# Transformer layer with two gated feed-forwards around sparse and stick-breaking attention

A Trainium2 kernel in Tile, and a series of changes to it. Each change is traced through the code, then its result is given.

The kernel keeps the 256 by 2048 activations in eight `xr` tiles and runs a gated feed-forward, a mixing block with two kinds of attention, and a second gated feed-forward on them. `linear` streams weights from DRAM through the four `raw` slots, `split` breaks each tile into a high and a low float32r part on ScalarE and VectorE, and three TensorE matmuls per step and token tile accumulate into the `acc` banks of PSUM. Side work such as norms, rotary angles and attention is written as generators in `lanes`. `linear` calls `pump()` after every k step but the last, which is 15 times for 16 steps, and each call moves every generator to its next yield, so the place of an instruction in program order follows from counting yields. Tile derives the waits from reads and writes of tiles in that order, and a tile's slot passes on once all accessors of the earlier holder are done.

## The inputs

The reference program's inputs, by name, type and shape:

~~~text
x: float32 [1, 256, 2048]
positions: int32 [1, 256]
ffn1_norm: float32 [1, 2048]
ffn1_w_gate: float32 [1, 2048, 5632]
ffn1_w_up: float32 [1, 2048, 5632]
ffn1_w_down: float32 [1, 5632, 2048]
mix_norm: float32 [1, 2048]
w_in: float32 [1, 2048, 5656]
nsa_q_norm: float32 [1, 128]
nsa_k_cmp_norm: float32 [1, 128]
nsa_k_slc_norm: float32 [1, 128]
nsa_k_win_norm: float32 [1, 128]
cmp_k_pos: float32 [1, 32, 128]
cmp_k_w1: float32 [1, 4096, 256]
cmp_k_w2: float32 [1, 256, 128]
cmp_v_pos: float32 [1, 32, 128]
cmp_v_w1: float32 [1, 4096, 256]
cmp_v_w2: float32 [1, 256, 128]
nsa_out_norm: float32 [1, 8, 128]
sb_out_norm: float32 [1, 8, 128]
w_out: float32 [1, 2048, 2048]
ffn2_norm: float32 [1, 2048]
ffn2_w_gate: float32 [1, 2048, 5632]
ffn2_w_up: float32 [1, 2048, 5632]
ffn2_w_down: float32 [1, 5632, 2048]
~~~

## The kernel

This version passes the check below.

~~~python
import math
from contextlib import ExitStack
import concourse.bass as bass
import concourse.tile as tile
from concourse import mybir
from concourse._compat import with_exitstack
from concourse.masks import make_identity
F32 = mybir.dt.float32
F32R = mybir.dt.float32r
BF16 = mybir.dt.bfloat16
I32 = mybir.dt.int32
AF = mybir.ActivationFunctionType
ALU = mybir.AluOpType
AX = mybir.AxisListType
PSUM = bass.MemoryType.PSUM
P = 128
D_MODEL = 2048
SEQ = 256
NT = SEQ // P
KD = D_MODEL // P
HD = 128
D_FF = 5632
CH = 512
NCH = D_FF // CH
FF_PARTS = [(0, 6), (6, 11)]
CMP_BLOCK = 32
CMP_STRIDE = 16
CMP_HIDDEN = 256
N_CMP = 15
EPS = 1e-6
NEG = -1e30
SCALE = HD ** -0.5
MAGIC = 12582912.0
PI = math.pi
TWO_PI_1 = 6.28125
TWO_PI_2 = 0.0019350051879882812
TWO_PI_3 = 2.0 * math.pi - TWO_PI_1 - TWO_PI_2
@with_exitstack
def hybrid_layer(ctx: ExitStack, tc: tile.TileContext, d: dict, out: bass.AP):
    nc = tc.nc
    cpool = ctx.enter_context(tc.tile_pool(name="cpool", bufs=1))
    wpool = ctx.enter_context(tc.tile_pool(name="wpool", bufs=4))
    xpool = ctx.enter_context(tc.tile_pool(name="xpool", bufs=1))
    spool = ctx.enter_context(tc.tile_pool(name="spool", bufs=2))
    psum = ctx.enter_context(tc.tile_pool(name="psum", bufs=4, space=PSUM))
    def acc(name):
        return psum.tile([P, CH], F32, tag="acc", name=name)
    def misc(name):
        return psum.tile([P, CH], F32, tag="misc", name=name)
    xr = [[xpool.tile([P, CH], F32, tag=f"xr{t}_{c}", name=f"xr{t}_{c}") for c in range(4)] for t in range(NT)]
    def load_x(c):
        for t in range(NT):
            nc.sync.dma_start(xr[t][c], d["x"][t * P:(t + 1) * P, c * CH:(c + 1) * CH])
    load_x(0)
    gains = cpool.tile([P, 4, KD], F32, tag="gains", name="gains")
    nc.scalar.dma_start(gains, d["gains"])
    nc.scalar.preload_act_table_set("silu_and_others")
    ident = cpool.tile([P, P], F32, tag="ident", name="ident")
    make_identity(nc, ident)
    ident_bf = cpool.tile([P, P], BF16, tag="identb", name="ident_bf")
    nc.vector.tensor_copy(ident_bf, ident)
    mask_a = cpool.tile([P, 4, P], BF16, tag="mask_a", name="mask_a")
    nc.gpsimd.memset(mask_a, 0.0)
    nc.gpsimd.affine_select(out=mask_a, in_=mask_a, pattern=[[0, 4], [-1, P]], compare_op=ALU.is_ge,
                            fill=NEG, base=0, channel_multiplier=1)
    mask_b = cpool.tile([P, 2, 2, P], BF16, tag="mask_b", name="mask_b")
    nc.gpsimd.memset(mask_b[:, :, 0, :], 0.0)
    nc.vector.tensor_copy(mask_b[:, :, 1, :], mask_a[:, 0:2, :])
    mask_c = cpool.tile([P, NT, 4, 16], BF16, tag="mask_c", name="mask_c")
    nc.gpsimd.memset(mask_c, 0.0)
    for t in range(NT):
        nc.gpsimd.affine_select(out=mask_c[:, t], in_=mask_c[:, t], pattern=[[0, 4], [-CMP_STRIDE, 16]],
                                compare_op=ALU.is_ge, fill=NEG, base=t * P - (CMP_BLOCK - 1),
                                channel_multiplier=1)
    nc.gpsimd.affine_select(out=mask_c[:, 0], in_=mask_c[:, 0], pattern=[[0, 4], [0, 16]], compare_op=ALU.is_ge,
                            fill=0.0, base=-(CMP_BLOCK - 1), channel_multiplier=1)
    cvalid = cpool.tile([P, 1], F32, tag="cvalid", name="cvalid")
    nc.gpsimd.memset(cvalid, 1.0)
    nc.gpsimd.affine_select(out=cvalid, in_=cvalid, pattern=[[0, 1]], compare_op=ALU.is_ge, fill=0.0,
                            base=-(CMP_BLOCK - 1), channel_multiplier=1)
    mask_s = cpool.tile([P, 3, P], BF16, tag="mask_s", name="mask_s")
    nc.gpsimd.memset(mask_s, 0.0)
    for i in (0, 2):
        nc.gpsimd.affine_select(out=mask_s[:, i, :], in_=mask_s[:, i, :], pattern=[[1, P]],
                                compare_op=ALU.is_ge, fill=NEG, base=-1, channel_multiplier=-1)
    usuf = cpool.tile([P, P], F32, tag="usuf", name="usuf")
    nc.gpsimd.memset(usuf, -1.0)
    nc.gpsimd.affine_select(out=usuf, in_=usuf, pattern=[[-1, P]], compare_op=ALU.is_ge, fill=0.0,
                            base=0, channel_multiplier=1)
    nones = cpool.tile([P, P], F32, tag="nones", name="nones")
    nc.gpsimd.memset(nones, -1.0)
    sel4 = cpool.tile([P, 32], F32, tag="sel4", name="sel4")
    for j in range(4):
        nc.vector.tensor_copy(sel4[32 * j:32 * j + 32, :], ident[32 * j:32 * j + 32, 32 * j:32 * j + 32])
    eps_c = cpool.tile([P, 1], F32, tag="eps", name="eps_c")
    nc.vector.memset(eps_c, EPS)
    def rsqrt_mean(ssq, n, count, act, tag):
        rows = ssq.shape[0]
        y = spool.tile([P, n], F32, tag=f"{tag}_y{n}", name=f"{tag}_y")[:rows]
        xm = spool.tile([P, n], F32, tag=f"rs_x{n}", name="rs_x")[:rows]
        t = spool.tile([P, n], F32, tag=f"rs_t{n}", name="rs_t")[:rows]
        xh = spool.tile([P, n], F32, tag=f"rs_h{n}", name="rs_h")[:rows]
        if act:
            nc.scalar.activation(xm, ssq, AF.Ln, bias=eps_c[:rows], scale=1.0 / count)
            nc.scalar.activation(y, xm, AF.Exp, scale=-0.5)
            nc.vector.tensor_scalar(xh, ssq, -0.5 / count, -0.5 * EPS, op0=ALU.mult, op1=ALU.add)
            rounds = 1
        else:
            ti = spool.tile([P, n], I32, tag=f"rs_i{n}", name="rs_i")[:rows]
            nc.vector.tensor_scalar(xm, ssq, 1.0 / count, EPS, op0=ALU.mult, op1=ALU.add)
            nc.vector.tensor_scalar(ti, xm.bitcast(I32), 1, None, op0=ALU.logical_shift_right)
            nc.vector.tensor_scalar(y.bitcast(I32), ti, -1, 0x5F3759DF, op0=ALU.mult, op1=ALU.add)
            nc.vector.tensor_scalar(xh, xm, -0.5, None, op0=ALU.mult)
            rounds = 4
        for _ in range(rounds):
            nc.vector.tensor_tensor(t, y, y, op=ALU.mult)
            nc.vector.tensor_tensor(t, t, xh, op=ALU.mult)
            nc.vector.scalar_tensor_tensor(y, t, 1.5, y, op0=ALU.add, op1=ALU.mult)
        return y
    def split(hi, lo, src):
        nc.scalar.copy(hi, src)
        nc.vector.tensor_tensor(lo, src, hi.bitcast(F32), op=ALU.subtract)
    def split_gain(hi, lo, src, gain):
        nc.scalar.activation(hi, src, AF.Copy, scale=gain)
        nc.vector.scalar_tensor_tensor(lo, src, gain, hi.bitcast(F32), op0=ALU.mult, op1=ALU.subtract)
    KT = 2
    lanes = []
    def spawn(gen):
        lanes.append(gen)
        step(gen)
    def step(gen):
        if next(gen, True):
            lanes.remove(gen)
    def pump():
        for gen in list(lanes):
            step(gen)
    def pump_until(cond):
        while not cond():
            pump()
    def wait(n):
        for _ in range(n):
            yield False
    def until(cond):
        while not cond():
            yield False
    def linear(w, k0, kn, c0, n, lhs, name):
        po = [acc(f"{name}_{t}") for t in range(NT)]
        wv = w.rearrange("(k p) n -> p k n", p=P)
        for ka in range(0, kn, KT):
            kb = min(KT, kn - ka)
            raw = wpool.tile([P, KT, CH], F32, tag="raw", name="w_raw")
            nc.sync.dma_start(raw[:, :kb, :n], wv[:, k0 + ka:k0 + ka + kb, c0:c0 + n])
            load_early(ka)
            for kc in range(0, kb, 2):
                kd = min(2, kb - kc)
                whi = wpool.tile([P, 2, CH], F32R, tag="whi", name="w_hi")
                wlo = wpool.tile([P, 2, CH], F32R, tag="wlo", name="w_lo")
                split(whi[:, :kd, :n], wlo[:, :kd, :n], raw[:, kc:kc + kd, :n])
                for j in range(kd):
                    k = ka + kc + j
                    for t in range(NT):
                        xhi, xlo = lhs(k, t)
                        s, e = k == 0, k == kn - 1
                        nc.tensor.matmul(po[t][:, :n], xhi, whi[:, j, :n], start=s, stop=False)
                        nc.tensor.matmul(po[t][:, :n], xhi, wlo[:, j, :n], start=False, stop=False)
                        nc.tensor.matmul(po[t][:, :n], xlo, whi[:, j, :n], start=False, stop=e)
                    if k < kn - 1:
                        pump()
        return po
    class Stage:
        def __init__(self, gain):
            self.gain = gain
            self.hi = [xpool.tile([P, 2, SEQ], F32R, tag=f"xhi{i}", name=f"xhi{i}") for i in range(KD // 2)]
            self.lo = [xpool.tile([P, 2, SEQ], F32R, tag=f"xlo{i}", name=f"xlo{i}") for i in range(KD // 2)]
            self.ssq = spool.tile([P, NT, 4], F32, tag="ssq", name="ssq")
            self.done = 0
        def square(self, c):
            for t in range(NT):
                sq = spool.tile([P, CH], F32, tag="sq", bufs=1, name="sq")
                nc.scalar.activation(sq, xr[t][c], AF.Square, accum_out=self.ssq[:, t, c:c + 1])
        def group(self, gi):
            c = gi // 2
            pt = misc("xt")
            for j in range(2):
                o = ((2 * gi + j) % 4) * P
                for t in range(NT):
                    nc.tensor.transpose(pt[:, j * SEQ + t * P:j * SEQ + (t + 1) * P], xr[t][c][:, o:o + P], ident)
            for j in range(2):
                k = 2 * gi + j
                split_gain(self.hi[gi][:, j], self.lo[gi][:, j], pt[:, j * SEQ:(j + 1) * SEQ],
                           gains[:, self.gain, k:k + 1])
            self.done = gi + 1
        def chunk(self, c):
            yield from wait(2)
            self.group(2 * c)
            yield False
            self.group(2 * c + 1)
            self.square(c)
            if c == 3:
                yield from wait(2)
                self.finish()
        def finish(self):
            s = spool.tile([P, NT], F32, tag="ssum", name="ssum")
            nc.vector.tensor_reduce(s, self.ssq, axis=AX.X, op=ALU.add)
            self.r = rsqrt_mean(s, NT, D_MODEL, False, "row")
        def lhs(self, k, t):
            while self.done <= k // 2:
                pump()
            return (self.hi[k // 2][:, k % 2, t * P:(t + 1) * P], self.lo[k // 2][:, k % 2, t * P:(t + 1) * P])
    def ffn(st, wg, wu, wd, after):
        with tc.tile_pool(name="gpool", bufs=1) as gpool:
            ghi, glo = {}, {}
            def to_gT(slot, sg):
                yield from wait(2)
                hi = gpool.tile([P, 4, SEQ], F32R, tag=f"ghi{slot}", name="ghi")
                lo = gpool.tile([P, 4, SEQ], F32R, tag=f"glo{slot}", name="glo")
                for i in range(2):
                    pt = misc("gt")
                    for j in range(2):
                        for t in range(NT):
                            nc.tensor.transpose(pt[:, j * SEQ + t * P:j * SEQ + (t + 1) * P],
                                                sg[t][:, (2 * i + j) * P:(2 * i + j + 1) * P], ident)
                    split(hi[:, 2 * i:2 * i + 2].rearrange("p a b -> p (a b)"),
                          lo[:, 2 * i:2 * i + 2].rearrange("p a b -> p (a b)"), pt)
                    yield False
                ghi[slot], glo[slot] = hi, lo
            def glhs(k, t):
                while k // 4 not in ghi:
                    pump()
                return ghi[k // 4][:, k % 4, t * P:(t + 1) * P], glo[k // 4][:, k % 4, t * P:(t + 1) * P]
            for pi, (c0, c1) in enumerate(FF_PARTS):
                ghi.clear()
                glo.clear()
                for c in range(c0, c1):
                    pg = linear(wg, 0, KD, c * CH, CH, st.lhs, "gate")
                    sg = []
                    for t in range(NT):
                        s = gpool.tile([P, CH], F32, tag=f"silu{t}", name="silu")
                        nc.scalar.activation(s, pg[t], AF.Silu, scale=st.r[:, t:t + 1])
                        sg.append(s)
                    pu = linear(wu, 0, KD, c * CH, CH, st.lhs, "up")
                    for t in range(NT):
                        nc.vector.scalar_tensor_tensor(sg[t], pu[t], st.r[:, t:t + 1], sg[t], op0=ALU.mult, op1=ALU.mult)
                    spawn(to_gT(c - c0, sg))
                for c in range(4):
                    pd = linear(wd, c0 * 4, (c1 - c0) * 4, c * CH, CH, glhs, "down")
                    for t in range(NT):
                        nc.vector.scalar_tensor_tensor(xr[t][c], pd[t], 0.5, xr[t][c], op0=ALU.mult, op1=ALU.add)
                    if pi == len(FF_PARTS) - 1:
                        after(c)
    st1 = Stage(0)
    def bg_start():
        for gi in range(2):
            st1.group(gi)
        for gi in range(2, 8):
            yield False
            yield False
            st1.group(gi)
        for c in range(4):
            st1.square(c)
        st1.finish()
        nc.scalar.dma_start(pos_i, d["positions"])
        nc.scalar.dma_start(invf, d["inv_freq"].partition_broadcast(P))
        yield from wait(16)
        rotary_angles()
    out_gain = gains[:, 3]
    pos_i = cpool.tile([P, NT], I32, tag="pos_i", name="pos_i")
    invf = cpool.tile([P, 64], F32, tag="invf", name="invf")
    cs = cpool.tile([P, NT, 64], F32, tag="cos", name="cos_t")
    sn = cpool.tile([P, NT, 64], F32, tag="sin", name="sin_t")
    def rotary_angles():
        pos_f = cpool.tile([P, NT], F32, tag="pos_f", name="pos_f")
        nc.vector.tensor_copy(pos_f, pos_i)
        rot = spool.tile([P, 4, NT, 64], F32, tag="sq", bufs=1, name="rot")
        ang, kk, tt = rot[:, 0], rot[:, 1], rot[:, 2]
        for t in range(NT):
            nc.vector.tensor_scalar(ang[:, t], invf, pos_f[:, t:t + 1], None, op0=ALU.mult)
        nc.vector.tensor_scalar(kk, ang, 1.0 / (2.0 * PI), MAGIC, op0=ALU.mult, op1=ALU.add)
        nc.vector.tensor_scalar(kk, kk, MAGIC, None, op0=ALU.subtract)
        for part in (TWO_PI_1, TWO_PI_2, TWO_PI_3):
            nc.vector.scalar_tensor_tensor(ang, kk, -part, ang, op0=ALU.mult, op1=ALU.add)
        pi32 = 3.1415925
        nc.vector.tensor_scalar(tt, ang, pi32, -pi32, op0=ALU.min, op1=ALU.max)
        nc.scalar.activation(sn, tt, AF.Sin)
        nc.vector.tensor_scalar(kk, ang, 0.5 * PI, -2.0 * PI, op0=ALU.is_gt, op1=ALU.mult)
        nc.vector.scalar_tensor_tensor(ang, ang, 0.5 * PI, kk, op0=ALU.add, op1=ALU.add)
        nc.vector.tensor_scalar(tt, ang, pi32, -pi32, op0=ALU.min, op1=ALU.max)
        nc.scalar.activation(cs, tt, AF.Sin)
    early = {0: 1, 2: 2, 4: 3}
    def load_early(ka):
        if ka in early:
            load_x(early.pop(ka))
    spawn(bg_start())
    st2 = Stage(1)
    ffn(st1, d["ffn1_w_gate"], d["ffn1_w_up"], d["ffn1_w_down"], lambda c: spawn(st2.chunk(c)))
    mctx = ExitStack()
    mp = mctx.enter_context(tc.tile_pool(name="mixpool", bufs=1))
    w_in = d["w_in"]
    have = {}
    def has(*keys):
        return lambda: all(k in have for k in keys)
    def tr(tag):
        return mp.tile([P, CH], F32, tag=tag, bufs=2, name=tag)
    def v3(ap, nh):
        return ap.rearrange("p (h d) -> p h d", h=nh)
    def make_tables():
        tabC = mp.tile([P, 4, NT, HD], F32, tag="slotA", name="tabC")
        tabS = mp.tile([P, 4, NT, HD], F32, tag="slotB", name="tabS")
        for gi, nm in enumerate((None, "nsa_k_slc_norm", "nsa_k_win_norm", "nsa_q_norm")):
            C, S = tabC[:, gi], tabS[:, gi]
            if nm is None:
                nc.vector.tensor_copy(C[:, :, 0:64], cs)
                nc.vector.tensor_copy(C[:, :, 64:128], cs)
                nc.vector.tensor_scalar(S[:, :, 0:64], sn, -1.0, None, op0=ALU.mult)
                nc.vector.tensor_copy(S[:, :, 64:128], sn)
                continue
            gb = mp.tile([P, HD], F32, tag="gbc", bufs=2, name="gb")
            nc.scalar.dma_start(gb, d[nm].partition_broadcast(P))
            g1 = gb[:, None, 0:64].to_broadcast([P, NT, 64])
            g2 = gb[:, None, 64:128].to_broadcast([P, NT, 64])
            nc.vector.tensor_tensor(C[:, :, 0:64], cs, g1, op=ALU.mult)
            nc.vector.tensor_tensor(C[:, :, 64:128], cs, g2, op=ALU.mult)
            nc.vector.scalar_tensor_tensor(S[:, :, 0:64], sn, -1.0, g2, op0=ALU.mult, op1=ALU.mult)
            nc.vector.tensor_tensor(S[:, :, 64:128], sn, g1, op=ALU.mult)
        return tabC, tabS
    def rope(src, nh, gi, t, normed):
        C = tabC[:, gi, t]
        S = tabS[:, gi, t]
        w = tr("w")[:, :nh * HD]
        s3, w3 = v3(src, nh), v3(w, nh)
        if normed:
            nc.scalar.activation(w, src, AF.Square)
            ss = spool.tile([P, nh], F32, tag=f"hss{nh}", name="hss")
            nc.vector.tensor_reduce(ss, w3, axis=AX.X, op=ALU.add)
            rk = rsqrt_mean(ss, nh, HD, True, "hd")
        nc.vector.tensor_tensor(w3[:, :, 0:64], s3[:, :, 64:128],
                                S[:, None, 0:64].to_broadcast([P, nh, 64]), op=ALU.mult)
        nc.vector.tensor_tensor(w3[:, :, 64:128], s3[:, :, 0:64],
                                S[:, None, 64:128].to_broadcast([P, nh, 64]), op=ALU.mult)
        nc.vector.tensor_tensor(s3, s3, C[:, None, :].to_broadcast([P, nh, HD]), op=ALU.mult)
        nc.vector.tensor_tensor(src, src, w, op=ALU.add)
        if normed:
            nc.vector.tensor_tensor(s3, s3, rk.unsqueeze(2).to_broadcast([P, nh, HD]), op=ALU.mult)
    def transpose_heads(src, nh, dst):
        pt = misc("ht")
        for h in range(nh):
            nc.tensor.transpose(pt[:, h * P:(h + 1) * P], src[:, h * HD:(h + 1) * HD], ident)
        nc.vector.tensor_copy(dst, v3(pt[:, :nh * P], nh))
    def evac(dst, src, scale):
        nc.scalar.activation(dst, src, AF.Copy, scale=scale)
    def bg_kcvc(pk):
        kvc = mp.tile([P, 4, SEQ], F32, tag="qn1", name="kvc")
        es = []
        for t in range(NT):
            e = tr("ev")
            evac(e, pk[t], r2[:, t:t + 1])
            es.append(e)
        for t in range(NT):
            rope(es[t][:, :2 * HD], 2, 0, t, False)
            yield from wait(3)
        for t in range(NT):
            pt = misc("kvt")
            for h in range(4):
                nc.tensor.transpose(pt[:, h * P:(h + 1) * P], es[t][:, h * HD:(h + 1) * HD], ident)
            nc.vector.tensor_copy(kvc[:, :, t * P:(t + 1) * P], v3(pt, 4))
            yield False
        parts = [(ci, la) for ci in range(2) for la in range(0, CMP_BLOCK, 4)]
        w1 = {}
        def load_w1(i):
            if i < len(parts):
                ci, la = parts[i]
                tl = mp.tile([P, 4, CMP_HIDDEN], F32, tag=("yhi2", "ylo2", "yhi3", "ylo3")[i % 4], name="w1")
                nc.sync.dma_start(tl, d[f"cmp_{'kv'[ci]}_w1"].rearrange("(l p) n -> p l n", p=P)[:, la:la + 4])
                w1[i] = tl
        for i in range(4):
            load_w1(i)
        bts, w2s = [], []
        for ci in range(2):
            nm = "kv"[ci]
            posT = mp.tile([P, CMP_BLOCK], F32, tag=f"posT{ci}", name="posT")
            nc.scalar.dma_start(posT, d[f"cmp_{nm}_pos"])
            w2 = mp.tile([P, 2, HD], F32, tag=f"w2{ci}", name="w2")
            nc.scalar.dma_start(w2, d[f"cmp_{nm}_w2"].rearrange("(c p) n -> p c n", p=P))
            w2s.append(w2)
            bt = mp.tile([P, CMP_BLOCK, 2, 16], F32, tag="pbuf", bufs=2, name="bt")
            bts.append(bt)
            nc.gpsimd.memset(bt[:, :, :, 15:16], 0.0)
            for h in range(2):
                base = kvc[:, 2 * ci + h, :]
                win = bass.AP(tensor=base.tensor, offset=base.offset,
                              ap=[list(base.ap[0]), [1, CMP_BLOCK], [CMP_STRIDE, N_CMP]])
                nc.vector.tensor_tensor(bt[:, :, h, 0:N_CMP], win,
                                        posT.unsqueeze(2).to_broadcast([P, CMP_BLOCK, N_CMP]), op=ALU.add)
        gk = mp.tile([32, HD], F32, tag="gkc", name="gkc")
        nc.scalar.dma_start(gk, d["nsa_k_cmp_norm"].partition_broadcast(32))
        yield from wait(5)
        for i, (ci, la) in enumerate(parts):
            if la == 0:
                ph = misc("cmph")
            for j in range(4):
                nc.tensor.matmul(ph[32 * j:32 * j + 32, :CMP_HIDDEN],
                                 bts[ci][:, la + j].rearrange("p h n -> p (h n)"), w1[i][:, j, :],
                                 start=la == 0, stop=la == CMP_BLOCK - 4)
            load_w1(i + 4)
            yield from wait(2)
            if la == CMP_BLOCK - 4:
                spawn(bg_compress(ci, ph, w2s[ci], gk))
    def bg_compress(ci, ph, w2, gk):
        hs = tr("oy")[:, :CMP_HIDDEN]
        nc.vector.tensor_copy(hs, ph[:, :CMP_HIDDEN])
        yield from wait(3)
        pg = misc("cmpg")
        for c in range(2):
            nc.tensor.matmul(pg[:, c * 32:(c + 1) * 32], hs[:, c * P:(c + 1) * P], sel4, start=True, stop=True)
        xg = spool.tile([P, 64], F32, tag="gx", name="gx")
        ug = spool.tile([P, 64], F32, tag="gu", name="gu")
        nc.vector.tensor_copy(xg, pg[:, :64])
        nc.vector.tensor_tensor(ug, xg, xg, op=ALU.mult)
        nc.vector.tensor_scalar(ug, ug, 0.044715, 1.0, op0=ALU.mult, op1=ALU.add)
        nc.vector.tensor_tensor(ug, ug, xg, op=ALU.mult)
        nc.vector.tensor_scalar(ug, ug, -2.0 * math.sqrt(2.0 / PI), 85.0, op0=ALU.mult, op1=ALU.min)
        nc.scalar.activation(ug, ug, AF.Exp)
        nc.vector.tensor_scalar(ug, ug, 1.0, None, op0=ALU.add)
        nc.vector.reciprocal(ug, ug)
        nc.vector.tensor_tensor(xg, xg, ug, op=ALU.mult)
        yield from wait(6)
        p2 = misc("cmpo")
        if ci == 0:
            for c in range(2):
                nc.tensor.matmul(p2[:32, :HD], xg[:, c * 32:(c + 1) * 32], w2[:, c, :], start=c == 0, stop=c == 1)
            kc = mp.tile([32, HD], F32, tag="kc", name="kc")
            sq = mp.tile([32, HD], F32, tag="kcs", name="kcs")
            nc.vector.tensor_copy(kc, p2[:32, :HD])
            nc.scalar.activation(sq, kc, AF.Square)
            ss = spool.tile([P, 1], F32, tag="kss", name="kss")[:32]
            nc.vector.tensor_reduce(ss, sq, axis=AX.X, op=ALU.add)
            rk = rsqrt_mean(ss, 1, HD, True, "kc")
            nc.vector.scalar_tensor_tensor(kc, kc, rk, gk, op0=ALU.mult, op1=ALU.mult)
            yield from wait(6)
            p3 = misc("kct")
            nc.tensor.transpose(p3[:, :32], kc, ident[:32, :32])
            kcT = mp.tile([P, 32], F32, tag="kcT", name="kcT")
            nc.vector.tensor_copy(kcT, p3[:, :32])
            have["kcT"] = kcT
        else:
            vc = mp.tile([16, 2, HD], F32, tag="vc", name="vc")
            for h in range(2):
                for c in range(2):
                    nc.tensor.matmul(p2[:16, h * HD:(h + 1) * HD], xg[:, c * 32 + h * 16:c * 32 + h * 16 + 16],
                                     w2[:, c, :], start=c == 0, stop=c == 1)
            nc.vector.tensor_copy(vc, p2[:16, :2 * HD].rearrange("p (h d) -> p h d", h=2))
            have["vc"] = vc
    def bg_kv(pk, bi):
        kt = mp.tile([P, 2, SEQ], F32, tag=f"kT{bi}", name="kT")
        vs = mp.tile([P, NT, 2 * HD], F32, tag=f"vS{bi}", name="vS")
        es = []
        for t in range(NT):
            e = tr("ev")
            evac(e[:, :2 * HD], pk[t][:, :2 * HD], r2[:, t:t + 1])
            evac(vs[:, t], pk[t][:, 2 * HD:], r2[:, t:t + 1])
            es.append(e)
        for t in range(NT):
            rope(es[t][:, :2 * HD], 2, 1 + bi, t, True)
            yield from wait(4)
        for t in range(NT):
            transpose_heads(es[t], 2, kt[:, :, t * P:(t + 1) * P])
            yield False
        have[f"kT{bi}"], have[f"vS{bi}"] = kt, vs
    yT = {}
    def head_out(po, yi, t):
        if t == 0:
            yT[yi] = [mp.tile([P, 4, SEQ], F32R, tag=f"y{p}{yi}", name=f"y{p}{yi}") for p in ("hi", "lo")] + [0]
        yhi, ylo, _ = yT[yi]
        y = tr("oy")
        nc.scalar.activation(y, po, AF.Square)
        ss = spool.tile([P, 4], F32, tag="hss4", name="hss")
        nc.vector.tensor_reduce(ss, v3(y, 4), axis=AX.X, op=ALU.add)
        ry = rsqrt_mean(ss, 4, HD, True, "hd")
        nc.vector.tensor_tensor(v3(y, 4), v3(po, 4), ry.unsqueeze(2).to_broadcast([P, 4, HD]), op=ALU.mult)
        yield from wait(5)
        pt = misc("yt")
        for h in range(4):
            nc.tensor.transpose(pt[:, h * P:(h + 1) * P], y[:, h * HD:(h + 1) * HD], ident)
        for h in range(4):
            g = out_gain[:, yi * 4 + h:yi * 4 + h + 1]
            split_gain(yhi[:, h, t * P:(t + 1) * P], ylo[:, h, t * P:(t + 1) * P], pt[:, h * P:(h + 1) * P], g)
        yT[yi][2] += 1
    def bg_gates(pq):
        gate = mp.tile([P, NT, 24], F32, tag="gate", name="gate")
        for t in range(NT):
            gt = gate[:, t]
            evac(gt, pq[t][:, :24], r2[:, t:t + 1])
            nc.vector.tensor_scalar(gt, gt, -1.0, 85.0, op0=ALU.mult, op1=ALU.min)
            nc.scalar.activation(gt, gt, AF.Exp)
            nc.vector.tensor_scalar(gt, gt, 1.0, None, op0=ALU.add)
            nc.vector.reciprocal(gt, gt)
        have["gate"] = gate
        yield True
    def bg_qn(pq, g):
        qT = mp.tile([P, 4, SEQ], F32, tag=f"qn{g}", name="qnT")
        es = []
        for t in range(NT):
            e = tr("ev")
            evac(e, pq[t], r2[:, t:t + 1])
            es.append(e)
        for t in range(NT):
            rope(es[t], 4, 3, t, True)
            yield from wait(5)
        for t in range(NT):
            transpose_heads(es[t], 4, qT[:, :, t * P:(t + 1) * P])
            yield False
        have[f"qn{g}"] = qT
        yield from until(has("kcT", "vc", "kT0", "kT1", "gate"))
        if g:
            yield from until(has("nsa0"))
        for t in range(NT):
            yield from bg_nsa(qT, g, t)
        have[f"nsa{g}"] = True
    def bg_nsa(qT, g, t):
        nk = (t + 1) * P
        sums = spool.tile([P, 4, 3], F32, tag="sums", name="sums")
        units = []
        for b in range(3):
            if b == 0:
                keys, kb = have["kcT"][:, g * 16:(g + 1) * 16], 16
                pm = mp.tile([P, 4, 16], F32, tag="pc", bufs=2, name="pc")
            else:
                keys, kb = have[f"kT{b - 1}"][:, g, :nk], nk
                pm = mp.tile([P, 4, SEQ], F32, tag="pbuf", bufs=2, name="pm")[:, :, :nk]
            hb = min(4, CH // kb)
            for h0 in range(0, 4, hb):
                ps = misc("sc")
                n = hb * kb
                if b == 0:
                    mk = mask_c[:, t].rearrange("p a b -> p (a b)")
                elif t == 0:
                    mk = mask_a.rearrange("p a b -> p (a b)")
                else:
                    mk = mask_b.rearrange("p a b c -> p (a b c)")
                nc.tensor.matmul(ps[:, :n], ident_bf, mk, start=True, stop=False, skip_group_check=True)
                for h in range(hb):
                    nc.tensor.matmul(ps[:, h * kb:(h + 1) * kb], qT[:, h0 + h, t * P:(t + 1) * P], keys,
                                     start=False, stop=True, skip_group_check=True)
                mx = spool.tile([P, 4], F32, tag="mx", bufs=4, name="mx")
                nc.vector.tensor_reduce(mx[:, :hb], v3(ps[:, :n], hb), axis=AX.X, op=ALU.max)
                nc.vector.tensor_scalar(mx[:, :hb], mx[:, :hb], -SCALE, None, op0=ALU.mult)
                for h in range(hb):
                    nc.scalar.activation(pm[:, h0 + h], ps[:, h * kb:(h + 1) * kb], AF.Exp,
                                         bias=mx[:, h:h + 1], scale=SCALE, accum_out=sums[:, h0 + h, b:b + 1])
                yield from wait(2)
            units.append(pm)
        coef = spool.tile([P, 4, 3], F32, tag="coef", name="coef")
        nc.vector.reciprocal(coef, sums)
        nc.vector.tensor_tensor(coef, coef, have["gate"][:, t, g * 12:(g + 1) * 12].rearrange("p (h b) -> p h b", b=3),
                                op=ALU.mult)
        if t == 0:
            nc.vector.tensor_scalar(coef[:, :, 0], coef[:, :, 0], cvalid, None, op0=ALU.mult)
        for b in range(3):
            kb = 16 if b == 0 else nk
            nc.vector.tensor_tensor(units[b], units[b], coef[:, :, b:b + 1].to_broadcast([P, 4, kb]), op=ALU.mult)
        yield from wait(3)
        po = misc("no")
        pend = None
        def pv(pT, kn, vv, first):
            for h in range(4):
                nc.tensor.matmul(po[:, h * HD:(h + 1) * HD], pT[:kn, h * P:(h + 1) * P], vv,
                                 start=first and h == 0, stop=True, skip_group_check=True)
        for b in range(3):
            pm = units[b]
            kb = 16 if b == 0 else nk
            for ki in range(0, kb, P):
                kn = min(P, kb - ki)
                pt = misc("pt")
                for h in range(4):
                    nc.tensor.transpose(pt[:kn, h * P:(h + 1) * P], pm[:, h, ki:ki + kn], ident)
                pT = tr("pT")
                if b == 1:
                    nc.vector.tensor_copy(pT[:kn], pt[:kn])
                else:
                    nc.scalar.copy(pT[:kn], pt[:kn])
                yield False
                if pend is not None:
                    pv(*pend)
                vv = have["vc"][:, g, :] if b == 0 else have[f"vS{b - 1}"][:, ki // P, g * HD:(g + 1) * HD]
                pend = (pT, kn, vv, b == 0)
        yield False
        pv(*pend)
        spawn(head_out(po, g, t))
    qsT = {}
    def bg_sbq(pq, off, nh, h0, tag):
        dst = mp.tile([P, nh, SEQ], F32, tag=tag, name=tag)
        es = []
        for t in range(NT):
            e = tr("ev")
            evac(e[:, :nh * HD], pq[t][:, off:off + nh * HD], rs2[:, t:t + 1])
            es.append(e)
        yield from wait(3)
        for t in range(NT):
            transpose_heads(es[t], nh, dst[:, :, t * P:(t + 1) * P])
            yield False
        for i in range(nh):
            qsT[h0 + i] = dst[:, i]
    aT = {}
    def bg_sbk(pk, si):
        ksT = mp.tile([P, 4, SEQ], F32, tag="slotA" if si == 0 else "qn0", name="ksT")
        es = []
        for t in range(NT):
            e = tr("ev")
            evac(e, pk[t], r2[:, t:t + 1])
            es.append(e)
        yield from wait(3)
        for t in range(NT):
            transpose_heads(es[t], 4, ksT[:, :, t * P:(t + 1) * P])
            yield False
        n = 3 * P
        if si:
            yield from until(has("nsa1", "sb0"))
        for h in range(4):
            if h % 2 == 0:
                if si == 0:
                    a2 = mp.tile([P, 2, 3, P], F32, tag=("yhi3", "ylo3")[h // 2], name="a")
                else:
                    a2 = mp.tile([P, 2, 3, P], F32, tag="pbuf", bufs=2, name="a")
            a = a2[:, h % 2]
            pz = misc("z")
            nc.tensor.matmul(pz[:, :n], ident_bf, mask_s.rearrange("p a b -> p (a b)"),
                             start=True, stop=False, skip_group_check=True)
            q = qsT[si * 4 + h]
            nc.tensor.matmul(pz[:, :SEQ], ksT[:, h, :P], q, start=False, stop=True, skip_group_check=True)
            nc.tensor.matmul(pz[:, SEQ:n], ksT[:, h, P:], q[:, P:], start=False, stop=True, skip_group_check=True)
            sp = tr("sp")[:, :n]
            nc.scalar.activation(sp, pz[:, :n], AF.Abs)
            nc.scalar.activation(sp, sp, AF.Exp, scale=-1.0)
            nc.scalar.activation(sp, sp, AF.Ln, bias=1.0)
            nc.vector.scalar_tensor_tensor(sp, pz[:, :n], 0.0, sp, op0=ALU.max, op1=ALU.add)
            yield from wait(4)
            nc.tensor.matmul(pz[:, :SEQ], usuf, sp[:, :SEQ], start=False, stop=True, skip_group_check=True)
            nc.tensor.matmul(pz[:, P:SEQ], nones, sp[:, SEQ:], start=False, stop=True, skip_group_check=True)
            nc.tensor.matmul(pz[:, SEQ:n], usuf, sp[:, SEQ:], start=False, stop=True, skip_group_check=True)
            nc.scalar.activation(a.rearrange("p a b -> p (a b)"), pz[:, :n], AF.Exp)
            aT[si * 4 + h] = a
    def bg_sbv(pv, si):
        vv = mp.tile([P, NT, CH], F32, tag="slotB" if si == 0 else "qn1", name="vsb")
        for t in range(NT):
            evac(vv[:, t], pv[t], r2[:, t:t + 1])
        yield from wait(1)
        yield from until(lambda: si * 4 + 3 in aT)
        for t in range(NT):
            po = misc("so")
            for h in range(4):
                for ki in range(t + 1):
                    nc.tensor.matmul(po[:, h * HD:(h + 1) * HD], aT[si * 4 + h][:, 2 if (t == 1 and ki == 1) else t],
                                     vv[:, ki, h * HD:(h + 1) * HD], start=ki == 0, stop=ki == t, skip_group_check=True)
            spawn(head_out(po, 2 + si, t))
            yield False
        have[f"sb{si}"] = True
    def proj(c0, n):
        return linear(w_in, 0, KD, c0, n, st2.lhs, "in")
    pk = proj(1024, CH)
    r2 = st2.r
    rs2 = spool.tile([P, NT], F32, tag="rs2", name="rs2")
    nc.vector.tensor_scalar(rs2, r2, SCALE, None, op0=ALU.mult)
    with tc.tile_critical():
        nc.scalar.preload_act_table_set("natural_log_exp_and_others")
        nc.scalar.activation(spool.tile([P, NT], F32, tag="tl", name="tl"), r2, AF.Exp, scale=-1.0)
    tabC, tabS = make_tables()
    spawn(bg_kcvc(pk))
    spawn(bg_kv(proj(1536, CH), 0))
    spawn(bg_kv(proj(2048, CH), 1))
    pq = proj(2560, 24 + 3 * HD)
    spawn(bg_gates(pq))
    spawn(bg_sbq(pq, 24, 3, 0, "qsA"))
    spawn(bg_qn(proj(0, CH), 0))
    spawn(bg_qn(proj(CH, CH), 1))
    spawn(bg_sbq(proj(2968, 3 * HD), 0, 3, 3, "qsB"))
    spawn(bg_sbq(proj(3352, 2 * HD), 0, 2, 6, "qsC"))
    spawn(bg_sbk(proj(3608, CH), 0))
    spawn(bg_sbv(proj(4632, CH), 0))
    pk = proj(3608 + CH, CH)
    pump_until(has("nsa1"))
    spawn(bg_sbk(pk, 1))
    spawn(bg_sbv(proj(4632 + CH, CH), 1))
    def ylhs(k, t):
        while k // 4 not in yT or yT[k // 4][2] < NT:
            pump()
        return yT[k // 4][0][:, k % 4, t * P:(t + 1) * P], yT[k // 4][1][:, k % 4, t * P:(t + 1) * P]
    st3 = Stage(2)
    for c in range(4):
        pw = linear(d["w_out"], 0, KD, c * CH, CH, ylhs, "wo")
        for t in range(NT):
            nc.vector.tensor_tensor(xr[t][c], pw[t], xr[t][c], op=ALU.add)
        spawn(st3.chunk(c))
    mctx.close()
    def to_out(c):
        for t in range(NT):
            nc.sync.dma_start(out[t * P:(t + 1) * P, c * CH:(c + 1) * CH], xr[t][c])
    ffn(st3, d["ffn2_w_gate"], d["ffn2_w_up"], d["ffn2_w_down"], to_out)
def kernel(**inputs):
    import numpy as np
    import concourse.bacc as bacc
    from concourse.bass_utils import run_bass_kernel_spmd
    a = {k: np.ascontiguousarray(v) for k, v in inputs.items()}
    arrays = {"x": a["x"].reshape(SEQ, D_MODEL),
              "positions": np.ascontiguousarray(a["positions"].reshape(NT, P).T),
              "inv_freq": (10000.0 ** (-np.arange(0, HD, 2) / HD)).astype(np.float32),
              "gains": np.ascontiguousarray(np.concatenate(
                  [a[nm].reshape(-1, P) for nm in ("ffn1_norm", "mix_norm", "ffn2_norm", "nsa_out_norm", "sb_out_norm")],
                  0).T.reshape(P, 4, KD))}
    for nm in ("nsa_q_norm", "nsa_k_cmp_norm", "nsa_k_slc_norm", "nsa_k_win_norm"):
        arrays[nm] = a[nm].reshape(HD)
    for nm in ("cmp_k_pos", "cmp_v_pos"):
        arrays[nm] = np.ascontiguousarray(a[nm].reshape(CMP_BLOCK, HD).T)
    for nm in ("ffn1_w_gate", "ffn1_w_up", "ffn1_w_down", "w_in", "cmp_k_w1", "cmp_k_w2", "cmp_v_w1", "cmp_v_w2",
               "w_out", "ffn2_w_gate", "ffn2_w_up", "ffn2_w_down"):
        arrays[nm] = a[nm].reshape(a[nm].shape[1:])
    nc = bacc.Bacc("TRN2", target_bir_lowering=False, num_devices=1)
    aps = {k: nc.dram_tensor(f"in_{k}", v.shape, mybir.dt.from_np(v.dtype), kind="ExternalInput").ap()
           for k, v in arrays.items()}
    out = nc.dram_tensor("out_0", (SEQ, D_MODEL), F32, kind="ExternalOutput").ap()
    with tile.TileContext(nc, schedule_with_timeline_sim=True) as tc:
        hybrid_layer(tc, aps, out)
    r = run_bass_kernel_spmd(nc, [{f"in_{k}": v for k, v in arrays.items()}], core_ids=[0])
    return r.results[0]["out_0"].reshape(1, SEQ, D_MODEL)
~~~

## The check

Each version is built for the chip and then run in the instruction-level simulator with its race detector on. The run must end, and the outputs must be finite and agree with the reference within bounds. A version can fail by a data race (a PSUM bank conflict among them), a semaphore race, a deadlock, NaN or inf, wrong values, a read of memory that it has not written, or a refusal by the build. The simulator fills memory that was never written with NaN and refuses most reads of bytes that still belong to an earlier tile. Tile gives a tile its slot at its first write; tiles of one tag take their slots in the order in which the code first writes them, while other ready work may be reordered; a deadlock over slots is found when the kernel is built.

## Change 1, to the kernel above

~~~diff
--- before.py
+++ after.py
@@ -174,9 +174,10 @@
             self.lo = [xpool.tile([P, 2, SEQ], F32R, tag=f"xlo{i}", name=f"xlo{i}") for i in range(KD // 2)]
             self.ssq = spool.tile([P, NT, 4], F32, tag="ssq", name="ssq")
             self.done = 0
-        def square(self, c):
+        def square(self, c, sq=None):
             for t in range(NT):
-                sq = spool.tile([P, CH], F32, tag="sq", bufs=1, name="sq")
+                if sq is None:
+                    sq = spool.tile([P, CH], F32, tag="sq", bufs=1, name="sq")
                 nc.scalar.activation(sq, xr[t][c], AF.Square, accum_out=self.ssq[:, t, c:c + 1])
         def group(self, gi):
             c = gi // 2
@@ -256,8 +257,9 @@
             yield False
             yield False
             st1.group(gi)
+        scratch = wpool.tile([P, KT, CH], F32, tag="raw", name="scratch")
         for c in range(4):
-            st1.square(c)
+            st1.square(c, scratch[:, 0])
         st1.finish()
         nc.scalar.dma_start(pos_i, d["positions"])
         nc.scalar.dma_start(invf, d["inv_freq"].partition_broadcast(P))
~~~

The change gives `square` an optional `sq` argument and has `bg_start` pass it a slice of a `scratch` tile drawn from the `raw` tag of `wpool`. Two things are to be checked: whether `scratch` can take and give back a `raw` slot among the weight tiles of `linear` without a cycle of waits, and whether both iterations of `square` may write the same `sq`.

When spawned, `bg_start` runs `group(0)` and `group(1)`. Each `pump()` then moves it by one yield, so `group(7)` and the first write of `scratch` fall at pump 12, after k = 11 of the first `linear`. Six weight tiles of tag `raw` come before it and the tile of `ka` = 12 after it, so `scratch` is the seventh taker of four slots. The release it needs is that of an earlier weight tile, which ends with the two reads in `split`. Those depend on `whi` and `wlo` slots and on matmuls of earlier groups, never on `scratch`. Its own eight accessors read `xr[t][c]`, whose loads use no `raw` slot. Every wait points backwards, so there is no circle.

`scratch[:, 0]` is [P, 512] in F32, the shape of `xr[t][c]`. Four calls with two `t` each write it eight times on ScalarE, in tracked write-after-write order, and nothing reads it. The sums leave through `accum_out` into eight different columns `self.ssq[:, t, c:c + 1]`. In `chunk`, which passes no `sq`, the tile made at t = 0 is reused at t = 1 in the same way.

Verdict: it passes the check.

Result: the version passed the check.

## Change 2, to the kernel above

~~~diff
--- before.py
+++ after.py
@@ -150,7 +150,6 @@
             kb = min(KT, kn - ka)
             raw = wpool.tile([P, KT, CH], F32, tag="raw", name="w_raw")
             nc.sync.dma_start(raw[:, :kb, :n], wv[:, k0 + ka:k0 + ka + kb, c0:c0 + n])
-            load_early(ka)
             for kc in range(0, kb, 2):
                 kd = min(2, kb - kc)
                 whi = wpool.tile([P, 2, CH], F32R, tag="whi", name="w_hi")
@@ -174,6 +173,7 @@
             self.lo = [xpool.tile([P, 2, SEQ], F32R, tag=f"xlo{i}", name=f"xlo{i}") for i in range(KD // 2)]
             self.ssq = spool.tile([P, NT, 4], F32, tag="ssq", name="ssq")
             self.done = 0
+            self.r = None
         def square(self, c):
             for t in range(NT):
                 sq = spool.tile([P, CH], F32, tag="sq", bufs=1, name="sq")
@@ -234,11 +234,16 @@
                 for c in range(c0, c1):
                     pg = linear(wg, 0, KD, c * CH, CH, st.lhs, "gate")
                     sg = []
-                    for t in range(NT):
-                        s = gpool.tile([P, CH], F32, tag=f"silu{t}", name="silu")
-                        nc.scalar.activation(s, pg[t], AF.Silu, scale=st.r[:, t:t + 1])
-                        sg.append(s)
+                    def silu():
+                        for t in range(NT):
+                            s = gpool.tile([P, CH], F32, tag=f"silu{t}", name="silu")
+                            nc.scalar.activation(s, pg[t], AF.Silu, scale=st.r[:, t:t + 1])
+                            sg.append(s)
+                    if st.r is not None:
+                        silu()
                     pu = linear(wu, 0, KD, c * CH, CH, st.lhs, "up")
+                    if not sg:
+                        silu()
                     for t in range(NT):
                         nc.vector.scalar_tensor_tensor(sg[t], pu[t], st.r[:, t:t + 1], sg[t], op0=ALU.mult, op1=ALU.mult)
                     spawn(to_gT(c - c0, sg))
@@ -249,14 +254,22 @@
                     if pi == len(FF_PARTS) - 1:
                         after(c)
     st1 = Stage(0)
+    xTv = d["xT"].rearrange("(k p) t -> p k t", p=P)
+    def load_xT(gi):
+        xt = xpool.tile([P, 2, SEQ], F32, tag=f"xr{gi % 2}_{gi // 2}", name="xt")
+        nc.sync.dma_start(xt, xTv[:, 2 * gi:2 * gi + 2])
+        for j in range(2):
+            split_gain(st1.hi[gi][:, j], st1.lo[gi][:, j], xt[:, j], gains[:, 0, 2 * gi + j:2 * gi + j + 1])
+        st1.done = gi + 1
     def bg_start():
-        for gi in range(2):
-            st1.group(gi)
-        for gi in range(2, 8):
-            yield False
-            yield False
-            st1.group(gi)
+        load_xT(0)
+        for gi in range(1, KD // 2):
+            yield False
+            load_xT(gi)
         for c in range(4):
+            yield from wait(2)
+            load_x(c)
+            yield from wait(2)
             st1.square(c)
         st1.finish()
         nc.scalar.dma_start(pos_i, d["positions"])
@@ -286,10 +299,6 @@
         nc.vector.scalar_tensor_tensor(ang, ang, 0.5 * PI, kk, op0=ALU.add, op1=ALU.add)
         nc.vector.tensor_scalar(tt, ang, pi32, -pi32, op0=ALU.min, op1=ALU.max)
         nc.scalar.activation(cs, tt, AF.Sin)
-    early = {0: 1, 2: 2, 4: 3}
-    def load_early(ka):
-        if ka in early:
-            load_x(early.pop(ka))
     spawn(bg_start())
     st2 = Stage(1)
     ffn(st1, d["ffn1_w_gate"], d["ffn1_w_up"], d["ffn1_w_down"], lambda c: spawn(st2.chunk(c)))
@@ -701,6 +710,7 @@
     from concourse.bass_utils import run_bass_kernel_spmd
     a = {k: np.ascontiguousarray(v) for k, v in inputs.items()}
     arrays = {"x": a["x"].reshape(SEQ, D_MODEL),
+              "xT": np.ascontiguousarray(a["x"].reshape(SEQ, D_MODEL).T),
               "positions": np.ascontiguousarray(a["positions"].reshape(NT, P).T),
               "inv_freq": (10000.0 ** (-np.arange(0, HD, 2) / HD)).astype(np.float32),
               "gains": np.ascontiguousarray(np.concatenate(
~~~

The change loads a transposed input `xT` through `xt` tiles that share the `xr` tags, moves chunk loads into `bg_start`, and lets `silu` run after the up projection. Two things are to be checked: whether each `xt` can obtain its single `xr` slot given what the opening `load_x(0)` writes, and whether `st1.r` is set by the time `silu` reads it.

The opening `load_x(0)` remains, so `xr[0][0]` and `xr[1][0]` are written first and take the only slots of tags `xr0_0` and `xr1_0` in `xpool`, which has `bufs=1`. `load_xT(0)` then wants an `xt` of tag `xr0_0`, and `load_xT(1)` one of `xr1_0`. `xr[0][0]` is released only after its last accessor: the residual updates and finally the store in `to_out`. The first residual update reads `pd`, which rests on the gate matmuls; the one at k = 0 reads `st1.hi[0]`, written by `split_gain` from the `xt` that is waiting. The circle is closed.

The jam spreads. With no matmul able to run, four `whi` tiles stay held and the fifth has no slot. The fifth to eighth `raw` tiles then wait for `split`, and the ninth, first of the up projection, cannot load.

`st1.r` is not at fault: `load_xT(7)` falls at pump 7, the squares at pumps 11, 15, 19 and 23, and `finish` at 23. The gate brings 15 pumps and the up projection 15 more, so the deferred `silu` would find it. The build stops in the deadlock over `xr0_0` and `xr1_0`.

Verdict: it deadlocks.

Result: the version deadlocked.

~~~text
DeadlockException: Deadlock detected!
Tile xt_151 (needed by I-152, InstDMACopy from kernel.py::260) is waiting for a slot of tag 'xr0_0' of pool 'xpool' (bufs=1); all of that tag's slots are held by xr0_0_70.
Tile xt_191 (needed by I-192, InstDMACopy from kernel.py::260) is waiting for a slot of tag 'xr1_0' of pool 'xpool' (bufs=1); all of that tag's slots are held by xr1_0_74.
Tile w_raw_379 (needed by I-380, InstDMACopy from kernel.py::152) is waiting for a slot of tag 'raw' of pool 'wpool' (bufs=4); all of that tag's slots are held by w_raw_293, w_raw_313, w_raw_335, w_raw_355.
Tile w_hi_295 (needed by I-297, InstTensorCopy from kernel.py::121) is waiting for a slot of tag 'whi' of pool 'wpool' (bufs=4); all of that tag's slots are held by w_hi_181, w_hi_211, w_hi_241, w_hi_271.
[cut]
~~~

## Change 3, to the kernel above

~~~diff
--- before.py
+++ after.py
@@ -51,9 +51,7 @@
     def load_x(c):
         for t in range(NT):
             nc.sync.dma_start(xr[t][c], d["x"][t * P:(t + 1) * P, c * CH:(c + 1) * CH])
-    load_x(0)
     gains = cpool.tile([P, 4, KD], F32, tag="gains", name="gains")
-    nc.scalar.dma_start(gains, d["gains"])
     nc.scalar.preload_act_table_set("silu_and_others")
     ident = cpool.tile([P, P], F32, tag="ident", name="ident")
     make_identity(nc, ident)
@@ -150,7 +148,6 @@
             kb = min(KT, kn - ka)
             raw = wpool.tile([P, KT, CH], F32, tag="raw", name="w_raw")
             nc.sync.dma_start(raw[:, :kb, :n], wv[:, k0 + ka:k0 + ka + kb, c0:c0 + n])
-            load_early(ka)
             for kc in range(0, kb, 2):
                 kd = min(2, kb - kc)
                 whi = wpool.tile([P, 2, CH], F32R, tag="whi", name="w_hi")
@@ -249,14 +246,21 @@
                     if pi == len(FF_PARTS) - 1:
                         after(c)
     st1 = Stage(0)
+    with tc.tile_pool(name="xin", bufs=1) as xin:
+        xTv = d["xT"].rearrange("(k p) t -> p k t", p=P)
+        for gi in range(KD // 2):
+            xt = xin.tile([P, 2, SEQ], F32, tag=f"xt{gi}", name="xt")
+            nc.scalar.dma_start(xt, xTv[:, 2 * gi:2 * gi + 2])
+            if gi == 0:
+                nc.scalar.dma_start(gains, d["gains"])
+            for j in range(2):
+                split_gain(st1.hi[gi][:, j], st1.lo[gi][:, j], xt[:, j], gains[:, 0, 2 * gi + j:2 * gi + j + 1])
+    st1.done = KD // 2
     def bg_start():
-        for gi in range(2):
-            st1.group(gi)
-        for gi in range(2, 8):
-            yield False
-            yield False
-            st1.group(gi)
+        yield from wait(4)
         for c in range(4):
+            load_x(c)
+            yield from wait(2)
             st1.square(c)
         st1.finish()
         nc.scalar.dma_start(pos_i, d["positions"])
@@ -286,10 +290,6 @@
         nc.vector.scalar_tensor_tensor(ang, ang, 0.5 * PI, kk, op0=ALU.add, op1=ALU.add)
         nc.vector.tensor_scalar(tt, ang, pi32, -pi32, op0=ALU.min, op1=ALU.max)
         nc.scalar.activation(cs, tt, AF.Sin)
-    early = {0: 1, 2: 2, 4: 3}
-    def load_early(ka):
-        if ka in early:
-            load_x(early.pop(ka))
     spawn(bg_start())
     st2 = Stage(1)
     ffn(st1, d["ffn1_w_gate"], d["ffn1_w_up"], d["ffn1_w_down"], lambda c: spawn(st2.chunk(c)))
@@ -701,6 +701,7 @@
     from concourse.bass_utils import run_bass_kernel_spmd
     a = {k: np.ascontiguousarray(v) for k, v in inputs.items()}
     arrays = {"x": a["x"].reshape(SEQ, D_MODEL),
+              "xT": np.ascontiguousarray(a["x"].reshape(SEQ, D_MODEL).T),
               "positions": np.ascontiguousarray(a["positions"].reshape(NT, P).T),
               "inv_freq": (10000.0 ** (-np.arange(0, HD, 2) / HD)).astype(np.float32),
               "gains": np.ascontiguousarray(np.concatenate(
~~~

The change fills `st1.hi` and `st1.lo` from a transposed input `xT` staged in a short-lived `xin` pool, and moves the loads of `gains` and `x` later. Two things are to be checked: whether `finish` sets `st1.r` before the first gate activation in `ffn` reads it, and whether the `xt` reads end before later tiles reuse the bytes of `xin`.

`bg_start` starts with `wait(4)`: one yield at the spawn and three at pumps 1 to 3. `load_x(0)` comes at pump 4, and each chunk then takes two pumps, so `square` falls at pumps 6, 8, 10 and 12, with `finish` in the same step as the last. The first gate `linear` has 16 steps and 15 pumps; `st1.done` is 8, above every k // 2, so `lhs` adds none. `st1.r` exists when `linear` returns and the Silu activation is written. Each `load_x(c)` precedes its `square(c)`, and the `gains` DMA precedes the first `split_gain`.

`xin` holds eight `xt` tiles under eight tags, so none waits for another. The next pool opened is `gpool`, and its first written tile is `silu`, from an activation that reads `pg[0]`. That bank is complete only after the matmuls of k = 0 to 15, which read `st1.hi` and `st1.lo` of all eight groups. Those are the outputs of the 32 `split_gain` instructions, the only readers of the `xt` tiles. Every read of `xin` has therefore ended before any byte of `gpool` is written.

Verdict: it passes the check.

Result: the version passed the check.

## Change 4, on top of change 3

~~~diff
--- before.py
+++ after.py
@@ -47,11 +47,13 @@
         return psum.tile([P, CH], F32, tag="acc", name=name)
     def misc(name):
         return psum.tile([P, CH], F32, tag="misc", name=name)
-    xr = [[xpool.tile([P, CH], F32, tag=f"xr{t}_{c}", name=f"xr{t}_{c}") for c in range(4)] for t in range(NT)]
+    xr = [[None] * 4 for _ in range(NT)]
     def load_x(c):
         for t in range(NT):
+            xr[t][c] = xpool.tile([P, CH], F32, tag=f"xr{t}_{c}", name=f"xr{t}_{c}")
             nc.sync.dma_start(xr[t][c], d["x"][t * P:(t + 1) * P, c * CH:(c + 1) * CH])
     gains = cpool.tile([P, 4, KD], F32, tag="gains", name="gains")
+    nc.scalar.dma_start(gains, d["gains"])
     nc.scalar.preload_act_table_set("silu_and_others")
     ident = cpool.tile([P, P], F32, tag="ident", name="ident")
     make_identity(nc, ident)
@@ -171,6 +173,7 @@
             self.lo = [xpool.tile([P, 2, SEQ], F32R, tag=f"xlo{i}", name=f"xlo{i}") for i in range(KD // 2)]
             self.ssq = spool.tile([P, NT, 4], F32, tag="ssq", name="ssq")
             self.done = 0
+            self.r = None
         def square(self, c):
             for t in range(NT):
                 sq = spool.tile([P, CH], F32, tag="sq", bufs=1, name="sq")
@@ -231,11 +234,16 @@
                 for c in range(c0, c1):
                     pg = linear(wg, 0, KD, c * CH, CH, st.lhs, "gate")
                     sg = []
-                    for t in range(NT):
-                        s = gpool.tile([P, CH], F32, tag=f"silu{t}", name="silu")
-                        nc.scalar.activation(s, pg[t], AF.Silu, scale=st.r[:, t:t + 1])
-                        sg.append(s)
+                    def silu():
+                        for t in range(NT):
+                            s = gpool.tile([P, CH], F32, tag=f"silu{t}", name="silu")
+                            nc.scalar.activation(s, pg[t], AF.Silu, scale=st.r[:, t:t + 1])
+                            sg.append(s)
+                    if st.r is not None:
+                        silu()
                     pu = linear(wu, 0, KD, c * CH, CH, st.lhs, "up")
+                    if not sg:
+                        silu()
                     for t in range(NT):
                         nc.vector.scalar_tensor_tensor(sg[t], pu[t], st.r[:, t:t + 1], sg[t], op0=ALU.mult, op1=ALU.mult)
                     spawn(to_gT(c - c0, sg))
@@ -246,19 +254,20 @@
                     if pi == len(FF_PARTS) - 1:
                         after(c)
     st1 = Stage(0)
-    with tc.tile_pool(name="xin", bufs=1) as xin:
-        xTv = d["xT"].rearrange("(k p) t -> p k t", p=P)
-        for gi in range(KD // 2):
-            xt = xin.tile([P, 2, SEQ], F32, tag=f"xt{gi}", name="xt")
-            nc.scalar.dma_start(xt, xTv[:, 2 * gi:2 * gi + 2])
-            if gi == 0:
-                nc.scalar.dma_start(gains, d["gains"])
-            for j in range(2):
-                split_gain(st1.hi[gi][:, j], st1.lo[gi][:, j], xt[:, j], gains[:, 0, 2 * gi + j:2 * gi + j + 1])
-    st1.done = KD // 2
+    xTv = d["xT"].rearrange("(k p) t -> p k t", p=P)
+    def load_xT(gi):
+        xt = xpool.tile([P, 2, SEQ], F32, tag=f"xr{gi % 2}_{gi // 2}", name="xt")
+        nc.sync.dma_start(xt, xTv[:, 2 * gi:2 * gi + 2])
+        for j in range(2):
+            split_gain(st1.hi[gi][:, j], st1.lo[gi][:, j], xt[:, j], gains[:, 0, 2 * gi + j:2 * gi + j + 1])
+        st1.done = gi + 1
     def bg_start():
-        yield from wait(4)
+        load_xT(0)
+        for gi in range(1, KD // 2):
+            yield False
+            load_xT(gi)
         for c in range(4):
+            yield from wait(2)
             load_x(c)
             yield from wait(2)
             st1.square(c)
~~~

The change drops the `xin` pool, stages `xT` in `xt` tiles under the `xr` tags, creates `xr` tiles inside `load_x`, and allows `silu` to follow the up projection. Two things are to be checked: whether each `xt` is released before `load_x` writes the `xr` tile of its tag, and whether `st1.r` is set before `silu` first uses it.

`load_xT(gi)` takes tag `xr{gi % 2}_{gi // 2}`, so the eight `xt` tiles use eight different tags, each the first taker of its single slot. `load_x(c)` now makes `xr[t][c]` itself, and the earlier holder of that tag is the `xt` with gi = 2c + t. That tile has four readers, two `split_gain` calls of two instructions each, which need only the DMA, `gains` and the `hi` and `lo` tiles at their first use. `load_xT(7)` is written at pump 7 and `load_x(0)` at pump 9, so the order per tag is `xt`, then `xr`. The release never depends on the tile that follows. Both are 2 KiB per partition, and every use of `xr[t][c]` is traced after its load.

With two waits of two yields per chunk, the squares fall at pumps 11, 15, 19 and 23, and `finish` at 23. After the gate's 15 pumps `self.r` is still `None`, so `silu` is skipped. The up projection carries the count to 30, `sg` is empty, and `silu` then reads a set `st1.r`. Until then two gate and two up tiles fill exactly the four `acc` slots.

Verdict: it passes the check.

Result: the version passed the check.

## Change 5, to the kernel above

~~~diff
--- before.py
+++ after.py
@@ -51,7 +51,6 @@
     def load_x(c):
         for t in range(NT):
             nc.sync.dma_start(xr[t][c], d["x"][t * P:(t + 1) * P, c * CH:(c + 1) * CH])
-    load_x(0)
     gains = cpool.tile([P, 4, KD], F32, tag="gains", name="gains")
     nc.scalar.dma_start(gains, d["gains"])
     nc.scalar.preload_act_table_set("silu_and_others")
@@ -150,7 +149,6 @@
             kb = min(KT, kn - ka)
             raw = wpool.tile([P, KT, CH], F32, tag="raw", name="w_raw")
             nc.sync.dma_start(raw[:, :kb, :n], wv[:, k0 + ka:k0 + ka + kb, c0:c0 + n])
-            load_early(ka)
             for kc in range(0, kb, 2):
                 kd = min(2, kb - kc)
                 whi = wpool.tile([P, 2, CH], F32R, tag="whi", name="w_hi")
@@ -249,14 +247,25 @@
                     if pi == len(FF_PARTS) - 1:
                         after(c)
     st1 = Stage(0)
+    xTv = d["xT"].rearrange("(k p) t -> p k t", p=P)
+    def load_xT(i):
+        xt = wpool.tile([P, 4, SEQ], F32, tag="raw", name="xt")
+        for g in range(2):
+            gi = 2 * i + g
+            nc.sync.dma_start(xt[:, 2 * g:2 * g + 2], xTv[:, 2 * gi:2 * gi + 2])
+        for g in range(2):
+            gi = 2 * i + g
+            for j in range(2):
+                split_gain(st1.hi[gi][:, j], st1.lo[gi][:, j], xt[:, 2 * g + j], gains[:, 0, 2 * gi + j:2 * gi + j + 1])
+            st1.done = gi + 1
     def bg_start():
-        for gi in range(2):
-            st1.group(gi)
-        for gi in range(2, 8):
-            yield False
-            yield False
-            st1.group(gi)
+        load_xT(0)
+        for i in range(1, 4):
+            yield from wait(3)
+            load_xT(i)
         for c in range(4):
+            load_x(c)
+            yield False
             st1.square(c)
         st1.finish()
         nc.scalar.dma_start(pos_i, d["positions"])
@@ -701,6 +710,7 @@
     from concourse.bass_utils import run_bass_kernel_spmd
     a = {k: np.ascontiguousarray(v) for k, v in inputs.items()}
     arrays = {"x": a["x"].reshape(SEQ, D_MODEL),
+              "xT": np.ascontiguousarray(a["x"].reshape(SEQ, D_MODEL).T),
               "positions": np.ascontiguousarray(a["positions"].reshape(NT, P).T),
               "inv_freq": (10000.0 ** (-np.arange(0, HD, 2) / HD)).astype(np.float32),
               "gains": np.ascontiguousarray(np.concatenate(
~~~

The change stages `xT` through `xt` tiles of the `raw` tag in `wpool`, and moves all loads of `x` into `bg_start` just before each `square`. Two things are to be checked: whether the `xt` tiles and the weight tiles can share the four `raw` slots without a cycle of waits, and whether `st1.r` is set before the first gate activation reads it.

`load_xT(0)` runs at the spawn and the next three at pumps 3, 6 and 9. Calling the weight tiles w0 to w7, the first writes under `raw` run xt0, w0, w1, xt1, w2, xt2, w3, w4, xt3, w5, w6, w7. An `xt` is released after its eight `split_gain` instructions, which need `gains` and first-use `hi` and `lo` tiles but no weight. A weight tile is released after `split`, which needs `whi` and `wlo` slots, freed by matmuls of the tile four weights earlier. The matmuls of wn read group n, filled by the `xt` numbered n // 2, and each of those stands before its weights: xt1 before w2, xt2 before w4, xt3 before w6. Every wait leads to an earlier entry, so no circle forms. Both shapes are 4 KiB per partition.

At pump 9 `load_x(0)` follows `load_xT(3)`. With one yield per chunk the squares fall at pumps 10, 11, 12 and 13, and `finish` at 13. `done` stays above k // 2 throughout, so `lhs` adds no pumps. The first gate `linear` has 15, so `st1.r` is set before the Silu activation is written.

Verdict: it passes the check.

Result: the version passed the check.

## Change 6, on top of change 1

~~~diff
--- before.py
+++ after.py
@@ -257,9 +257,8 @@
             yield False
             yield False
             st1.group(gi)
-        scratch = wpool.tile([P, KT, CH], F32, tag="raw", name="scratch")
         for c in range(4):
-            st1.square(c, scratch[:, 0])
+            st1.square(c)
         st1.finish()
         nc.scalar.dma_start(pos_i, d["positions"])
         nc.scalar.dma_start(invf, d["inv_freq"].partition_broadcast(P))
~~~

The change removes the `scratch` tile from `bg_start` and calls `st1.square(c)` with its default, so that `square` allocates one `sq` tile per call. Two things are to be checked: whether both iterations over `t` may write that one `sq` tile, and whether the single `sq` slot is free each time the next `square` call or `rot` first writes it.

With `sq` left at `None`, the test inside the loop allocates a tile at t = 0, and at t = 1 `sq` is already set, so both Square activations of a call write the same [P, 512] tile. Both run on ScalarE, the second is tracked as write-after-write on the first, and no instruction reads the squares. What `finish` reduces is `self.ssq`, filled through `accum_out` in a separate column `[:, t, c:c + 1]` for each pair. Overwriting `sq` loses nothing.

The tag `sq` has one slot and thirteen takers in order: four calls for `st1`, then `rot`, then four each for `st2` and `st3`. The `st1` calls come at pump 12 and `rot` sixteen pumps later, at pump 28. A `square` tile is free after its two activations, which read only `xr[t][c]`. `rot` is 4 x 2 x 64 F32, the same 2 KiB, and is free after the last `nc.scalar.activation(cs, tt, AF.Sin)`. Its inputs are `invf` and `pos_f`, and its results go to `sn` and `cs` in `cpool`. No holder waits on a later taker, so the slot passes along.

Verdict: it passes the check.

Result: the version passed the check.
